# A change to a kernel

A Trainium2 kernel in raw Bass. Each change is traced through the code before it is run; then its result is given, and at the end why.

## The inputs

From the reference program:

~~~python
D_MODEL = 2048
BATCH = 1
SEQ = 256
DEPTH = 2
N_MIXERS = 2
FOX_HEADS = 16
FOX_HEAD_DIM = D_MODEL // FOX_HEADS
RET_HEADS = 8
RET_QK_DIM = D_MODEL // RET_HEADS
RET_V_DIM = 2 * RET_QK_DIM
D_FF = 4 * D_MODEL
Q_BLOCK = 128
RET_CHUNK = 128
RMS_EPS = 1e-6
ROPE_BASE = 10000.0
N_FOX = (DEPTH + 1) // 2
N_RET = DEPTH // 2
kernel_name = "fox_retnet_hybrid_trunk"
_drawn_inputs = setup_inputs
def setup_inputs(seed: int = 0) -> dict:
    key = jax.random.key(seed)
    ks = jax.random.split(key, 24)
    D = D_MODEL
    def w(k, shape, fan_in):
        return jax.random.normal(k, shape, jnp.float32) * (fan_in ** -0.5)
    def gain(k, shape):
        return 1.0 + 0.05 * jax.random.normal(k, shape, jnp.float32)
    fd = FOX_HEADS * FOX_HEAD_DIM
    rk = RET_HEADS * RET_QK_DIM
    rv = RET_HEADS * RET_V_DIM
    return {
        "x": jax.random.normal(ks[0], (BATCH, SEQ, D), jnp.float32),
        "fox_norm": gain(ks[1], (N_FOX, D)),
        "fox_wq": w(ks[2], (N_FOX, D, fd), D),
        "fox_wk": w(ks[3], (N_FOX, D, fd), D),
        "fox_wv": w(ks[4], (N_FOX, D, fd), D),
        "fox_wf": w(ks[5], (N_FOX, D, FOX_HEADS), D),
        "fox_bf": jax.random.uniform(ks[6], (N_FOX, FOX_HEADS), jnp.float32, 1.0, 5.0),
        "fox_wo": w(ks[7], (N_FOX, fd, D), fd),
        "ret_norm": gain(ks[8], (N_RET, D)),
        "ret_wq": w(ks[9], (N_RET, D, rk), D),
        "ret_wk": w(ks[10], (N_RET, D, rk), D),
        "ret_wv": w(ks[11], (N_RET, D, rv), D),
        "ret_wg": w(ks[12], (N_RET, D, rv), D),
        "ret_gn": gain(ks[13], (N_RET, rv)),
        "ret_wo": w(ks[14], (N_RET, rv, D), rv),
        "mlp_norm": gain(ks[15], (DEPTH, D)),
        "mlp_up": w(ks[16], (DEPTH, D, D_FF), D),
        "mlp_down": w(ks[17], (DEPTH, D_FF, D), D_FF),
        "final_norm": gain(ks[18], (D,)),
    }
def setup_inputs(seed=0):
    import zlib
    import numpy as np
    out = dict(_drawn_inputs(seed))
    spreads = {}
    factors = {'ret_gn': 3.155}
    for name, (base, spread) in spreads.items():
        noise = np.random.default_rng([zlib.crc32(name.encode()), seed]).standard_normal(out[name].shape)
        drawn = base * np.exp(spread * noise) if base else spread * noise
        out[name] = __import__('jax').numpy.asarray(drawn.astype(out[name].dtype))
    for name, factor in factors.items():
        out[name] = (out[name] * factor).astype(out[name].dtype)
    return out
~~~

## The kernel

This version passes the check below. Parts that the changes do not touch are left out, as marked.

~~~python
from collections import namedtuple
from contextlib import ExitStack
import concourse.bass as bass
from concourse import mybir
from concourse.alu_op_type import AluOpType as ALU
F32 = mybir.dt.float32
F32R = mybir.dt.float32r
ACT = mybir.ActivationFunctionType
AX_X = mybir.AxisListType.X
P = 128
D = 2048
S = 256
TOKS = S // P
# ... lines 14 to 16 left out
SLOTS = KT // PER_SLOT
SW = PER_SLOT * NB
RAW = 4
QUADS = D // NB
FOX_HEADS, FOX_DIM = 16, 128
HPG = NB // FOX_DIM
GROUPS = FOX_HEADS // HPG
# ... lines 24 to 30 left out
FOX_PAIRS = QUADS // 2
# ... lines 32 to 75 left out
def list_units():
# ... lines 77 to 79 left out
    def add(kind, sums=0, first_bank="acc"):
# ... lines 81 to 96 left out
    sums = X_SUMS_OF_RET - 1
# ... lines 98 to 105 left out
A_SUMS_OF_FOX, X_SUMS_OF_RET, A_SUMS_OF_RET = 1, SUPER + 3, SUPER + 4
# ... lines 107 to 169 left out
        before = [held[p] for p in mine if p in held]
# ... lines 171 to 177 left out
    pieces, first = [], 0
# ... lines 179 to 191 left out
def place_loads():
    places, filled, holds, free_at = {}, {}, {}, {}
    for u in range(len(UNITS)):
        heads, more = of_heads(u), u < FOX_PAIRS or u == wo_unit(1, 1)
        slots = [(heads, r) for r in range(RAW_WIDE if not heads else RAW_LAST if more else RAW)]
# ... lines 197 to 203 left out
        for n in range(loads_of(u)):
            slot = min(slots, key=lambda s: free_at[s])
            first = slot[1] * (SW if heads else WIDE_NB) // NB
# ... lines 207 to 216 left out
GRID = P // TB
# ... lines 218 to 238 left out
DIRECT_TURNS = [at + OF_FOUR for at in MLP_NORM_AT]
GAIN_QUADS = ([], [QUADS - 1], [], range(QUADS))
GAIN_IN = (0, 1, 1, 5)
COPIES = sum((i - 1) % 4 >= 2 for i in range(1, PAIRS - 1))
# ... lines 243 to 254 stand in the diff
        self.off = dict.fromkeys(names, 0)
    def __call__(self, name, more=0):
        base, off = self.base[name], self.off[name] + more
        return off if isinstance(base, int) and base == 0 else base + off
    def up(self, name, by=1):
        self.off[name] += by
    def loop(self, eng, n, body, **per_round):
        before, start = dict(self.base), dict(self.off)
        with eng.Fori(0, n) as i:
            for k, d in per_round.items():
                self.base[k] = i * d + before[k]
            body(i)
        moved = {k: self.off[k] - start[k] for k in self.off if self.off[k] != start[k]}
        assert moved == per_round, (moved, per_round)
        for k, d in per_round.items():
            self.base[k] = before[k]
            self.off[k] = start[k] + n * d
def build_trunk(nc, x, x_t, w_stream, w_wide, gains, gains_t, gn, wf, bf, consts, decay, out):
    with ExitStack() as ctx:
        def sb(name, cols, dt=F32, parts=P):
            return ctx.enter_context(nc.sbuf_tensor(name, [parts, cols], dt))
# ... lines 276 to 279 left out
        h = sb("h", TOKS * D)
        xT_at = nc.sbuf_base
        xT_hi, xT_lo = sb("xT_hi", TOKS * D, F32R), sb("xT_lo", TOKS * D, F32R)
        aT_hi, aT_lo = sb("aT_hi", TOKS * D, F32R), sb("aT_lo", TOKS * D, F32R)
        work_at = nc.sbuf_base
        work = sb("work", RAW * SW + 21 * 256)
        raw, scratch = work[:, 0:RAW * SW], work[:, RAW * SW:]
        w_at = nc.sbuf_base
        w_hi, w_lo = sb("w_hi", (SLOTS + 1) * SW, F32R), sb("w_lo", (SLOTS + 1) * SW, F32R)
        const_at = nc.sbuf_base
        const = sb("const", C_END)
# ... lines 291 to 295 left out
        tail_hi = other_view("tail_hi", SW, F32, w_at + SLOTS * SW * word)
# ... lines 297 to 299 left out
        stage_both, evac_both = sb("stage", TOKS * NB), sb("evac", TOKS * NB)
        stage, evac = ([part[:, t * NB:(t + 1) * NB] for t in range(TOKS)] for part in (stage_both, evac_both))
        wf_split = sb("wf_split", max(WF_COLS + P - 2 * FOX_HEADS, 6 * P), F32R)
        negc_rows = wf_split[:, 0:3 * P]
        negc = wf_split[0:C_ROWS, 0:3 * P]
        pick = wf_split[:, 3 * P:3 * P + HPG]
# ... lines 306 to 312 stand in the diff
        mask = const[:, C_MASK:C_MASK + 3 * P]
        at = [0]
        def cols(n):
# ... lines 316 to 329 left out
        c_group = cols(TOKS * HPG)
# ... lines 331 to 333 left out
        kT, qT = cut(0, HPG * S), cut(1024, HPG * S)
        v_fox = [cut(2048 + t * NB, NB) for t in range(TOKS)]
        probs = [cut(3072 + b * 384, 384) for b in range(2)]
        pT = cut(3840, HPG * 384)
        wf_raw = cut(0, KT * FOX_HEADS)
# ... lines 339 to 345 stand in the diff
        qkT = cut(0, 4 * S)
        ret_sums = cut(1024, 2 * NB)
        ring_tail = [part[:, n * NB:(n + 1) * NB] for part in (tail_hi, tail_lo) for n in range(2)]
# ... lines 349 to 387 left out
        def a_sums_places(more):
            (_, _, hi0, lo0), (_, _, hi1, lo1), (_, _, *rest) = sums_places(X_SUMS_OF_MLP[0] + 1)
            c = slice(2 * P, third) if more else slice(0, 2 * P)
            rest_hi, rest_lo, sums = (part.rearrange("p (k c) -> p k c", c=third)[:, :, c]
                                      for part in (*rest, mlp_sums[:, third:4 * third]))
            return [(mlp_sums[:, c], *((hi1, lo1) if more else (hi0, lo0))), (sums, rest_hi, rest_lo)]
# ... lines 394 to 406 left out
        sc = [bank(f"sc{b}") for b in range(2)]
        mix = [bank(f"mix{b}") for b in range(2)]
        def banks_of(u):
            return (*acc, *sc) if UNITS[u].first_bank == "acc" else (*sc, *acc)
# ... lines 411 to 430 left out
        zeros_set = sem("zeros_set")
# ... lines 432 to 439 left out
        cum_src, cum_done, cum_out = sem("cum_src"), sem("cum_done"), sem("cum_out")
# ... lines 441 to 476 left out
        park = nc.dram_tensor("park", (TURNS, P, TOKS * NB), F32, kind="Internal").ap()
        qk_park = nc.dram_tensor("qk_park", (RET_HEADS, P, TOKS * NB), F32, kind="Internal").ap()
        block = ctx.enter_context(nc.Block())
# ... lines 480 to 489 left out
        def wait_used(eng, u, t):
            unit = UNITS[u]
            if unit.kind == ONE_BLOCK and t == last_tile(u, 0):
                eng.wait_ge(qk_done[1], unit.ones + 1)
# ... lines 494 to 506 left out
        def _(sp):
# ... lines 508 to 511 left out
            def load_xT(piece):
                first, end = XT_PIECES[piece]
                c = slice(KT + first * S if piece else 0, KT + end * S)
                at = KT * FOX_HEADS
# ... lines 516 to 533 left out
            for s in range(SLOTS):
# ... lines 535 to 538 left out
                if s == 1:
                    sp.dma_start(const[:, 0:P], consts[:, 0:P]).then_inc(ident_in, 16)
            sp.dma_start(const[:, P:C_END], consts[:, P:C_END]).then_inc(const_in, 16)
            def load_blocks(first, last, before):
                with sp.Fori(first, last) as b:
                    for s in range(SLOTS):
                        sp.wait_ge(lo_made, b * SLOTS + (s - RAW + 1 - before * SLOTS))
                        sp.dma_start(raw[:, s % RAW * SW:(s % RAW + 1) * SW],
                                     w_stream[bass.ds(b, 1), s].rearrange("o p n -> (o p) n")
# ... lines 548 to 556 left out
            def load_units():
                for u in range(len(UNITS)):
                    for load in range(loads_of(u)):
# ... lines 560 to 567 left out
                        if u < FOX_PAIRS and not taken_from and last >= RAW * UNITS_OF_SLOT:
                            sp.wait_ge(score_done, FOX_HEADS)
# ... lines 570 to 579 left out
                sp.wait_ge(scaled_dve, 2 + n)
                c = slice(n * NB, (n + 1) * NB)
                sp.dma_start(out[P:2 * P, c], y[:, D + n * NB:D + (n + 1) * NB]).then_inc(stored, 16)
            sp.wait_ge(stored, 16 * (1 + QUADS))
# ... lines 584 to 590 stand in the diff
            def wait_last_use_of_x(u):
                pool.wait_ge(w_done, UNITS[u].pairs + 1)
            pool.wait_ge(lo_made, SLOTS)
            pool.dma_start(turn_gains[:, :], gains_t).then_inc(turn_gains_in, 16)
            def turn(n):
# ... lines 596 to 599 left out
                rows = park[n].rearrange("(a c) (b k) -> b c a k", a=GRID, b=GRID)
                for g in range(GRID):
                    pool.dma_start(fetched_to(n)[g * TB:(g + 1) * TB, :].rearrange("p (a k) -> p a k", a=GRID),
                                   rows[g]).then_inc(fetched, 16)
# ... lines 604 to 611 left out
            def turn_qk(hd):
# ... lines 613 to 615 left out
                wait(pool, score_done, FOX_HEADS + hd)
                rows = qk_park[hd].rearrange("(a c) (b k) -> b c a k", a=GRID, b=GRID)
                for g in range(GRID):
                    pool.dma_start(qkT[g * TB:(g + 1) * TB, :].rearrange("p (a k) -> p a k", a=GRID),
                                   rows[g]).then_inc(qk_fetched, 16)
            def head(hd):
# ... lines 622 to 627 left out
                for t in range(TOKS):
                    pool.wait_ge(silu_made[t], hd + 1)
                    pool.tensor_tensor(gate_r[t], gate_r[t], gn_t, ALU.mult).then_inc(gated[t], 1)
# ... lines 631 to 639 left out
        def _(pe):
            T = Tally("block", "tr0", "tr1", "staged0", "staged1", "group", "ret_head")
            def product(lhs, tok, first, last):
                hi_t, lo_t = lhs
                for s in range(first, last):
                    if s == 0:
                        wait(pe, acc_out[tok], T("block"))
                    if tok == 0:
                        pe.wait_ge(lo_made, T("block") * SLOTS + (s + 1))
                    for kk in range(PER_SLOT):
                        kt = s * PER_SLOT + kk
                        x_cols = slice(tok * D + kt * P, tok * D + (kt + 1) * P)
                        w_cols = slot_cols(s, kk)
                        pe.matmul(acc[tok][:, :], hi_t[:, x_cols], w_hi[:, w_cols], start=(kt == 0), stop=False)
                        pe.matmul(acc[tok][:, :], hi_t[:, x_cols], w_lo[:, w_cols], start=False, stop=False)
                        m = pe.matmul(acc[tok][:, :], lo_t[:, x_cols], w_hi[:, w_cols], start=False,
                                      stop=(kt == KT - 1))
                    if s == SLOTS - 1:
                        m.then_inc(acc_done[tok], 1)
                    elif tok == TOKS - 1:
                        m.then_inc(w_used, 1)
            def batch(tok, by_act=False, blocks_ago=0):
# ... lines 662 to 667 left out
                for j in range(NB // P):
                    m = pe.transpose(tr[tok][:, j * P:(j + 1) * P], stage[tok][:, j * P:(j + 1) * P], ident)
                m.then_inc(tr_done[tok], 1)
                T.up(f"tr{tok}")
            def run_block(lhs, mid0, mid1):
                product(lhs, 0, 0, 5)
                mid0()
                product(lhs, 0, 5, 8)
                product(lhs, 1, 0, 4)
                mid1()
                product(lhs, 1, 4, 8)
                T.up("block")
            xT, aT = (xT_hi, xT_lo), (aT_hi, aT_lo)
# ... lines 681 to 706 left out
            def forget_gate():
                pe.wait_ge(wf_made, 1)
                pe.wait_ge(zeros_set, 2)
                z = sc[1][:, 0:S]
                for kt in range(KT):
                    f_cols = slice(kt * 2 * FOX_HEADS, kt * 2 * FOX_HEADS + P)
# ... lines 713 to 717 left out
            def turn_gate():
                pe.wait_ge(gate_out, 1)
                rows = 2 * FOX_HEADS
                for t in range(TOKS):
                    m = pe.transpose(sc[0][:, t * rows:(t + 1) * rows], gate_rows[:, t * P:(t + 1) * P],
# ... lines 723 to 735 stand in the diff
            def scores(j):
                b = sc[j % 2]
                if j == 0:
                    pe.wait_ge(cum_out, T("group") + 1)
                    for t in range(TOKS):
                        pe.wait_ge(tr_out[t], T(f"tr{t}"))
                if j >= 2:
                    pe.wait_ge(score_out, T("group") * HPG + (j - 1))
                ones_at_j = pick[:, j:j + 1].broadcast_to([P, P])
# ... lines 745 to 748 left out
            def transpose_probs(j):
                b = mix[j % 2]
                pe.wait_ge(probs_made, T("group") * HPG + (j + 1))
                if j >= 2:
                    pe.wait_ge(pT_out, T("group") * HPG + (j - 1))
                for part in range(3):
                    m = pe.transpose(b[:, part * P:(part + 1) * P], probs[j % 2][:, part * P:(part + 1) * P], ident)
                m.then_inc(pT_done, 1)
            def mix_values(tok, blocks_ago):
                pe.wait_ge(acc_out[tok], T("block", 1 - blocks_ago))
                pe.wait_ge(pT_out, T("group") * HPG)
                wait(pe, tr_out[tok], T(f"tr{tok}"))
                for j in range(HPG):
# ... lines 762 to 768 left out
                        m = pe.matmul(o, v_fox[1][:, v_cols], pj[:, 2 * P:3 * P], start=False, stop=True)
                m.then_inc(tr_done[tok], 1)
                T.up(f"tr{tok}")
            def k_own():
# ... lines 773 to 781 stand in the diff
                product(xT, 0, 1, 3)
                scores(0)
                product(xT, 0, 3, 5)
# ... lines 785 to 793 stand in the diff
                transpose_probs(2)
                product(xT, 1, 2, 5)
                transpose_probs(3)
                T.up("group")
                product(xT, 1, 5, 7)
                mix_values(0, 0)
                product(xT, 1, 7, 8)
# ... lines 801 to 811 left out
            both_of_slot(acc, 2)
            k_pending()
            turn_gate()
            both_of_slot(acc, 3)
# ... lines 816 to 832 stand in the diff
                pe.matmul(bank[:, :], x_hi, w_hi[:, c], start=start, stop=False, skip_group_check=True)
                pe.matmul(bank[:, :], x_hi, w_lo[:, c], start=False, stop=False, skip_group_check=True)
                return pe.matmul(bank[:, :], x_lo, w_hi[:, c], start=False, stop=stop, skip_group_check=True)
# ... lines 836 to 838 left out
            def s_part(u, which, kk):
                at = (which * (KT_SEVEN if of_heads(u) else KT_WIDE) // 2 + kk) * P
                for first, n, hi_t, lo_t in sums_places(UNITS[u].sums):
# ... lines 842 to 871 left out
            def seven_pair(u, lhs, between, turned=False, after_block=False, heads_done=0):
# ... lines 873 to 876 left out
                pe.wait_ge(s_lo, unit.sums)
# ... lines 878 to 888 left out
                if after_block:
                    pe.wait_ge(qk_out[0], unit.ones)
# ... lines 891 to 897 left out
                for t in range(SEVEN, tiles_of(u)):
                    half, s = (t - SEVEN) // REST, (t - SEVEN) % REST
                    if (half, s) == (1, 0):
                        if after_block:
                            pe.wait_ge(qk_out[1], unit.ones)
# ... lines 903 to 908 left out
            def fill_banks():
                pe.wait_ge(pT_out, FOX_HEADS)
                pe.wait_ge(score_out, FOX_HEADS)
                for bank in (mix[0], *sc):
                    pe.matmul(bank[:, :], xT_hi[:, 0:P], xT_hi[:, 0:NB], start=True, stop=True)
            def wide_pair(u, lhs, heads_done=0, end=False, first_turn=None, more=0):
# ... lines 915 to 928 left out
                pe.wait_ge(s_lo, unit.sums)
# ... lines 930 to 1039 left out
        def _(act):
            T = Tally("block", "tr0", "tr1", "squared", "group", "ret_head", "norm", "p5", "copy0", "copy1")
            def split(first, last, block0=False):
                for s in range(first, last):
                    use = s // RAW + 1
                    if block0:
                        act.wait_ge(raw_in[s % RAW], 16 * use)
                    else:
                        act.wait_ge(raw_in[s % RAW], T("block") * (16 * SLOTS // RAW) + 16 * (SLOTS // RAW + use))
                        if s == SLOTS - 1:
                            act.wait_ge(acc_done[1], T("block", 1))
                        else:
                            act.wait_ge(w_used, T("block") * (SLOTS - 1) + (s + 1))
                    act.activation(w_hi[:, s * SW:(s + 1) * SW], raw[:, s % RAW * SW:(s % RAW + 1) * SW],
                                   ACT.Copy).then_inc(hi_made, 1)
# ... lines 1055 to 1067 left out
            def square(tok, quad, onto=None):
                wait(act, squared, T("squared"))
                act.activation(evac[tok][:, :] if onto is None else onto, h[:, bass.ds(quad * NB + tok * D, NB)], ACT.Square,
                               accum_out=sumsq[:, bass.ds(quad + tok * QUADS, 1)]).then_inc(squared, 1)
# ... lines 1072 to 1120 left out
            def exponentials(j):
                act.wait_ge(score_out, T("group") * HPG + (j + 1))
# ... lines 1123 to 1127 left out
            def probs_T(j):
                act.wait_ge(pT_done, T("group") * HPG + (j + 1))
# ... lines 1130 to 1153 left out
            def group_and_k(g):
                q_and_v(g)
                proj(rstd, kT)
# ... lines 1157 to 1169 left out
            act.activation(gate_l, gate_e, ACT.Ln, bias=1.0).then_inc(gate_ln, 1)
# ... lines 1171 to 1227 left out
            def seed_u(u, heads_done=0):
# ... lines 1229 to 1232 left out
                if u == 0:
                    act.wait_ge(pT_out, FOX_HEADS)
# ... lines 1235 to 1598 left out
        def _(dve):
            T = Tally("block", "hi0", "hi1", "step", "norm", "mixer_norm", "group", "ret_head", "full", "folded")
            def step(ins):
                ins.then_inc(dve_step, 1)
                T.up("step")
                dve.wait_ge(dve_step, T("step"))
            def split(first, last, block0=False):
                for s in range(first, last):
                    dve.wait_ge(hi_made, s + 1 if block0 else T("block") * SLOTS + (SLOTS + s + 1))
                    c = slice(s * SW, (s + 1) * SW)
                    dve.tensor_tensor(w_lo[:, c], raw[:, s % RAW * SW:(s % RAW + 1) * SW],
                                      w_hi[:, c].bitcast(F32), ALU.subtract).then_inc(lo_made, 1)
            def batch_lo(tok, dst_hi, dst_lo, quad):
# ... lines 1612 to 1614 left out
                dve.tensor_tensor(dst_lo[:, c], tr[tok][:, :], dst_hi[:, c].bitcast(F32),
                                  ALU.subtract).then_inc(tr_out[tok], 1)
            def gained(tok, quad):
                n = T("norm") - 1
                dve.tensor_tensor(stage[tok][:, :], h[:, quad * NB + tok * D:(quad + 1) * NB + tok * D],
                                  gain_places[n][quad], ALU.mult).then_inc(staged[tok], 1)
            def mean_squares():
# ... lines 1622 to 1624 left out
                dve.tensor_scalar(mean_eps, mean_sq, 1.0 / D, EPS, ALU.mult, ALU.add).then_inc(mean_made, 1)
                dve.wait_ge(mean_made, T("norm"))
            def norm_for_mixer():
# ... lines 1628 to 1630 left out
                step(dve.reciprocal(rstd, root))
                dve.tensor_scalar(rstd_q, rstd, FOX_DIM ** -0.5, None, ALU.mult).then_inc(norm_made, 1)
            def norm_for_mlp():
                mean_squares()
                step(dve.reciprocal(inv_ms, mean_eps))
            def x_lo(kt):
# ... lines 1637 to 1639 left out
                dve.scalar_tensor_tensor(lo_cols, in_toks(xT_raw[:, kt * S:(kt + 1) * S]), gain_cols[:, kt:kt + 1],
                                         hi_cols.bitcast(F32), ALU.mult, ALU.subtract).then_inc(xT_made, 1)
# ... lines 1642 to 1644 left out
            dve.tensor_tensor(w_lo[:, 0:NB], raw[:, 0:NB], w_hi[:, 0:NB].bitcast(F32),
                              ALU.subtract).then_inc(half_made, 1)
            x_lo(1)
            dve.wait_ge(hi_made, 1)
            dve.tensor_tensor(w_lo[:, NB:SW], raw[:, NB:SW], w_hi[:, NB:SW].bitcast(F32),
                              ALU.subtract).then_inc(lo_made, 1)
            for s in range(1, SLOTS):
                x_lo(2 * s)
                split(s, s + 1, block0=True)
# ... lines 1654 to 1657 left out
            dve.tensor_tensor(wf_lo, wf_raw.rearrange("p (k h) -> p k h", k=KT), wf_hi.bitcast(F32),
                              ALU.subtract).then_inc(wf_made, 1)
            split(0, 2)
            norm_for_mixer()
            split(2, 4)
            def masked(j):
                head = T("group") * HPG
                b, p, s_bank = 2 * (j % 2), probs[j % 2], sc[j % 2]
# ... lines 1666 to 1668 left out
                dve.scalar_tensor_tensor(p[:, 0:P], s_bank[:, 0:P], c_group[:, j:j + 1], mask[:, 0:P],
                                         ALU.add, ALU.add)
                step(dve.scalar_tensor_tensor(p[:, P:3 * P], s_bank[:, P:3 * P], c_group[:, HPG + j:HPG + j + 1],
                                              mask[:, P:3 * P], ALU.add, ALU.add))
# ... lines 1673 to 1675 left out
            def normalised(j):
                b, p = 2 * (j % 2), probs[j % 2]
                dve.wait_ge(exp_made, T("group") * HPG + (j + 1))
                step(dve.reciprocal(row_inv[:, b:b + 2], row_sum[:, b:b + 2]))
                dve.tensor_scalar(p[:, 0:P], p[:, 0:P], row_inv[:, b:b + 1], None, ALU.mult)
                dve.tensor_scalar(p[:, P:3 * P], p[:, P:3 * P], row_inv[:, b + 1:b + 2], None,
                                  ALU.mult).then_inc(probs_made, 1)
            def k_part():
                split(0, 8)
                T.up("block")
            def gate_rows_out():
                dve.wait_ge(gate_done, 1)
                dve.tensor_copy(gate_rows, sc[1][0:2 * FOX_HEADS, 0:S]).then_inc(gate_out, 1)
            def log_sigmoid():
# ... lines 1690 to 1692 left out
                step(dve.tensor_copy(gate_parts, sc[0][:, 0:TOKS * 2 * FOX_HEADS]))
                parts = gate_parts.rearrange("p (t c h) -> p t c h", t=TOKS, c=2)
                step(dve.tensor_tensor(gate_z.rearrange("p (t h) -> p t h", t=TOKS), parts[:, :, 0, :],
                                       parts[:, :, 1, :], ALU.add))
                for t in range(TOKS):
                    f_cols = slice(t * FOX_HEADS, (t + 1) * FOX_HEADS)
                    step(dve.scalar_tensor_tensor(gate_z[:, f_cols], gate_z[:, f_cols], rstd[:, t:t + 1], bias_f,
                                                  ALU.mult, ALU.add))
# ... lines 1701 to 1707 stand in the diff
                a21, a22 = parts[0][:, 0:pair], parts[0][:, pair:2 * pair]
                T.up("full")
                dve.wait_ge(full_out, T("full"))
                step(dve.tensor_tensor(s[S1], a21, a22, ALU.subtract))
                step(dve.tensor_tensor(s[S2], a11, s[S1], ALU.subtract))
                dve.tensor_tensor(s[S3], a11, a21, ALU.subtract)
# ... lines 1714 to 1734 stand in the diff
                masked(0)
                normalised(0)
                masked(1)
                normalised(1)
                masked(2)
# ... lines 1740 to 1746 stand in the diff
                if not sums:
                    batch_lo(0, aT_hi, aT_lo, g)
                split(4, 8)
                T.up("block")
                T.up("group")
                if sums:
# ... lines 1753 to 1755 left out
            def group_and_k(g):
                q_and_v(g)
                k_part()
            split(4, 5)
            gate_rows_out()
            split(5, 8)
# ... lines 1762 to 1772 stand in the diff
                    ins = dve.tensor_tensor(lo_t, sums[:, first:first + n], hi_t.bitcast(F32), ALU.subtract)
                ins.then_inc(s_lo, 1)
            def a_sums_low(n):
                dve.wait_ge(s_hi, n)
                for sums, hi_t, lo_t in a_sums_places(False):
                    ins = dve.tensor_tensor(lo_t, sums, hi_t.bitcast(F32), ALU.subtract)
                ins.then_inc(s_lo, 1)
            def more_sums_low(n):
                dve.wait_ge(more_hi, n)
                for sums, hi_t, lo_t in a_sums_places(True):
                    ins = dve.tensor_tensor(lo_t, sums, hi_t.bitcast(F32), ALU.subtract)
                ins.then_inc(more_lo, 1)
            def lo(u, t):
                dve.wait_ge(mlp_hi, tile_count(u, t))
                src = mlp_raw(u, load_of(u, t))
                for first, place, n in pieces_of(u, t):
                    c = ring_cols(place, n)
                    ins = dve.tensor_tensor(w_lo[:, c], src[:, first * NB:(first + n) * NB], w_hi[:, c].bitcast(F32),
                                            ALU.subtract)
# ... lines 1792 to 1794 left out
            def fold(tok, quad, part, scaled=True):
                if scaled:
                    ins = dve.scalar_tensor_tensor(h_quad(tok, quad), part, inv_ms[:, tok:tok + 1], h_quad(tok, quad),
                                                   ALU.mult, ALU.add)
                else:
                    ins = dve.tensor_tensor(h_quad(tok, quad), part, h_quad(tok, quad), ALU.add)
                ins.then_inc(folded, 1)
                T.up("folded")
            def add_bank(tok, quad, bank, done, out, count, scaled=True):
                dve.wait_ge(done, count)
                dve.wait_ge(folded, T("folded"))
                if scaled:
                    ins = dve.scalar_tensor_tensor(h_quad(tok, quad), bank[:, :], inv_ms[:, tok:tok + 1],
                                                   h_quad(tok, quad), ALU.mult, ALU.add)
                else:
                    ins = dve.tensor_tensor(h_quad(tok, quad), bank[:, :], h_quad(tok, quad), ALU.add)
                ins.then_inc(out, 1)
            def add_copy(tok, quad, out, count, scaled=True):
                dve.wait_ge(out, count)
                if scaled:
                    ins = dve.scalar_tensor_tensor(h_quad(tok, quad), tr[tok], inv_ms[:, tok:tok + 1], h_quad(tok, quad),
                                                   ALU.mult, ALU.add)
                else:
                    ins = dve.tensor_tensor(h_quad(tok, quad), tr[tok], h_quad(tok, quad), ALU.add)
# ... lines 1819 to 1841 left out
            def turn_lo(n, dst_hi, dst_lo, quad):
                dve.wait_ge(turn_hi_made, n + 1 - sum(k < n for k in DIRECT_TURNS))
                dve.tensor_tensor(in_toks_and_tiles(dst_lo, quad), fetched_tiles(n),
                                  in_toks_and_tiles(dst_hi, quad).bitcast(F32), ALU.subtract).then_inc(turn_out, 1)
            def turn_columns_lo(n, dst_hi, dst_lo, quad):
                for j in range(NB // P):
                    kt = 2 * DIRECT_TURNS.index(n) * KT + quad * NB // P + j
                    dve.wait_ge(column_hi, DIRECT_TURNS.index(n) * (NB // P) + j + 1)
                    for t in range(TOKS):
                        ins = dve.scalar_tensor_tensor(in_toks_and_tiles(dst_lo, quad)[:, t, j], fetched_tiles(n)[:, t, j],
# ... lines 1852 to 1855 left out
            def turned_sums(n):
# ... lines 1857 to 1863 left out
                dve.tensor_tensor(s[S4], a12, s[S2], ALU.subtract).then_inc(s_made, 1)
            def wide_sums(n, quad, made=s_made):
# ... lines 1866 to 1873 left out
                dve.tensor_tensor(s[S4], a12, s[S2], ALU.add).then_inc(made, 1)
            def sum_to(dst, bank, part, done, out, count):
                dve.wait_ge(done, count)
                dve.tensor_tensor(dst, bank[:, :], part, ALU.add).then_inc(out, 1)
            def low_v(hd, tok, src):
                dve.wait_ge(v_hi_made[tok], hd + 1)
                dve.scalar_tensor_tensor(v_lo[tok], src, rstd[:, tok:tok + 1], v_hi[tok].bitcast(F32),
                                         ALU.mult, ALU.subtract).then_inc((x_out, v_low_made)[tok], 1)
# ... lines 1882 to 1887 left out
            def mean_of_o(hd):
                dve.wait_ge(gsq, TOKS * (hd + 1))
                dve.tensor_scalar(gmean, gsum, 1.0 / RET_V, EPS, ALU.mult, ALU.add).then_inc(gmean_made, 1)
# ... lines 1891 to 1897 left out
            def gated_out(hd, tok):
                dve.wait_ge(gated[tok], hd + 1)
                dve.wait_ge(o_out, TOKS * (hd + 1))
                dve.tensor_tensor(stage[tok][:, :], evac[tok][:, :], gate_r[tok], ALU.mult).then_inc(staged[tok], 1)
            def u_part(u, parts):
                wait_used(dve, u, TAU2)
                dve.wait_ge(t1_out, UNITS[u].sevens + 1)
                dve.tensor_tensor(parts[1], parts[0], mix[0][:, :], ALU.subtract).then_inc(u_made, 1)
            def v_part(u, parts):
                wait_used(dve, u, TAU1)
                dve.wait_ge(u_made, UNITS[u].sevens + 1)
                dve.tensor_tensor(parts[2], mix[1][:, :], parts[1], ALU.subtract).then_inc(v_made, 1)
            def g_part(u, parts):
                dve.wait_ge(p7_out, UNITS[u].sevens + 1)
                dve.wait_ge(v_made, UNITS[u].sevens + 1)
                dve.tensor_tensor(parts[3], parts[2], parts[3], ALU.subtract).then_inc(g_made, 1)
            def seed_e(u):
# ... lines 1915 to 1918 left out
                dve.tensor_tensor(banks_of(u)[2][:, :], p5[:, :], mix[0][:, :],
                                  ALU.add if sign_of(u) < 0 else ALU.subtract).then_inc(e_seeded, 1)
            def seed_w(u):
# ... lines 1922 to 1924 left out
                dve.tensor_tensor(w[:, :], p5[:, :], z[:, :], ALU.subtract).then_inc(w_seeded, 1)
# ... lines 1926 to 1928 left out
            def tau1(u):
# ... lines 1930 to 1932 left out
                dve.tensor_tensor(r11, r11, r12, ALU.add).then_inc(sum_made, 1)
            def tau3(u):
                r12, r22 = (mlp_raw(u, load) for load in (1, 2))
                wait_landed(dve, u, 2)
                dve.tensor_tensor(r12, r12, r22, ALU.add).then_inc(sum_made, 1)
            def tau13(u):
                r11, r12, r22 = (mlp_raw(u, load) for load in range(3))
                wait_landed(dve, u, 1)
                dve.tensor_tensor(r11, r11, r12, ALU.add).then_inc(sum_made, 1)
                wait_landed(dve, u, 2)
                dve.tensor_tensor(r12, r12, r22, ALU.add).then_inc(sum_made, 1)
            def tau2(u):
                r11, r22 = mlp_raw(u, 0), mlp_raw(u, 2)
                wait_whole(u, 1)
                dve.tensor_tensor(r11, r11, r22, ALU.add).then_inc(sum_made, 1)
            def tau4(u):
# ... lines 1949 to 1951 left out
                dve.tensor_tensor(r11, r11, r21, ALU.add).then_inc(sum_made, 1)
# ... lines 1953 to 2163 left out
            def rotated(hd, tok):
# ... lines 2165 to 2175 left out
                dve.tensor_tensor(o[:, :, 1, :], r[2], r[3], ALU.add).then_inc(rotated_made, 1)
# ... lines 2177 to 2180 left out
            def decayed(hd):
                dve.wait_ge(score_done, FOX_HEADS + hd + 1)
# ... lines 2183 to 2185 left out
                dve.tensor_tensor(inner_lo, inner, inner_hi.bitcast(F32), ALU.subtract).then_inc(inner_made, 1)
# ... lines 2187 to 2304 left out
            dve.tensor_scalar(mean_eps_tok, mean_tok, 1.0 / D, EPS, ALU.mult, ALU.add).then_inc(mean_made, 1)
            for t in range(TOKS):
# ... lines 2307 to 2314 left out
                for c in pieces:
                    dve.tensor_scalar(y[:, c], y[:, c], rstd_tok[:, col], None, ALU.mult).then_inc(scaled_dve, 1)
def weight_stream(fox_wk, fox_wq, fox_wv, fox_wo, ret_wq, ret_wk, ret_wv, ret_wg, ret_wo, mlp_up, mlp_down):
# ... lines 2318 to 2346 left out
    for g in range(GROUPS):
# ... lines 2348 to 2369 left out
def shape_constants():
    import numpy as np
    table = np.zeros((P, C_END), np.float32)
    i = np.arange(P)
    table[:, C_ID:C_ID + P] = np.eye(P)
    table[:, C_TRI:C_TRI + P] = i[:, None] <= i[None, :]
    table[:, C_ONE:C_ONE + P] = 1.0
    diagonal = np.where(i[None, :] <= i[:, None], 0.0, MASKED)
    table[:, C_MASK:C_MASK + P] = diagonal
    table[:, C_MASK + 2 * P:C_MASK + 3 * P] = diagonal
    half = RET_QK // 2
    inv = np.float32(10000.0) ** (-np.arange(half, dtype=np.float32) / np.float32(half))
    for t in range(TOKS):
# ... lines 2383 to 2390 stand in the diff
    for hd in range(RET_HEADS):
        same = np.where(diff >= 0, np.exp(log_gamma[hd] * np.maximum(diff, 0.0)), 0.0) * RET_QK ** -0.5
        decay[hd, :, 0:P] = same
        decay[hd, :, P:2 * P] = np.exp(log_gamma[hd] * (diff + P)) * RET_QK ** -0.5
        decay[hd, :, 2 * P:] = same
    return table, decay
def kernel(x, fox_norm, fox_wq, fox_wk, fox_wv, fox_wf, fox_bf, fox_wo, ret_norm, ret_wq, ret_wk, ret_wv,
# ... lines 2398 to 2402 left out
    rows = lambda v: np.broadcast_to(a(v)[..., None, :], a(v).shape[:-1] + (P, a(v).shape[-1]))
    table, decay = shape_constants()
# ... lines 2405 to 2407 left out
    arrays = {
# ... lines 2409 to 2413 left out
        "gains": np.ascontiguousarray(np.stack([
            rows(mlp_norm)[0], rows(ret_norm)[0], rows(mlp_norm)[1], rows(final_norm)])),
        "gains_t": np.ascontiguousarray(np.concatenate(
            [a(v).reshape(KT, P).T for v in (a(mlp_norm)[0], a(ret_norm)[0], a(mlp_norm)[1])], axis=1)),
        "gn": np.ascontiguousarray(rows(a(ret_gn)[0].reshape(RET_HEADS, RET_V))),
        "wf": np.ascontiguousarray(a(fox_wf)[0].reshape(KT, P, FOX_HEADS).transpose(1, 0, 2).reshape(P, -1)),
        "bf": np.ascontiguousarray(rows(fox_bf)[0]),
        "consts": table,
# ... lines 2422 to 2424 left out
    ins = [nc.dram_tensor(f"in_{n}", v.shape, F32, kind="ExternalInput").ap() for n, v in arrays.items()]
# ... lines 2426 to 2429 left out
~~~

## The check

Each version is built for the chip and then run in the instruction-level simulator with its race detector on. The run must end, and the outputs must be finite and agree with the reference within bounds. A version can fail by a data race, a semaphore race, a deadlock, NaN or inf, wrong values, a read of memory that it has not written, or a refusal by the build. The simulator fills memory that was never written with NaN and refuses most reads of bytes that still belong to an earlier tile.

## Change 1, to the kernel above

~~~diff
--- before.py
+++ after.py
@@ -243,12 +243,11 @@
 C_ID, C_TRI, C_ONE, C_MASK = 0, P, 2 * P, 3 * P
 C_COS = C_MASK + 3 * P
 C_SIN = C_COS + TOKS * P
-C_PICK = C_SIN + TOKS * P
-C_END = C_PICK + HPG
+C_END = C_SIN + TOKS * P
 XT_PIECES = ((0, 4), (4, 8), (8, 12), (12, 16))
 WARM = 8
 LO_ROW = 32
-C_ROWS = LO_ROW + HPG
+C_ROWS = 2 * LO_ROW
 class Tally:
     def __init__(self, *names):
         self.base = dict.fromkeys(names, 0)
@@ -306,7 +305,8 @@
         stat = sb("stat", 56)
         junk = sb("junk", NB)
         turn_gains = sb("turn_gains", 3 * KT)
-        log_f_group = sb("log_f_group", TOKS * C_ROWS)
+        log_f_rows = sb("log_f_rows", TOKS * LO_ROW)
+        c_all = sb("c_all", TOKS * FOX_HEADS)
         ident = const[:, C_ID:C_ID + P]
         tri = const[:, C_TRI:C_TRI + P]
         ones = const[:, C_ONE:C_ONE + P]
@@ -339,7 +339,6 @@
         gate_z, gate_a, gate_e, gate_l, gate_m = (cut(3840 + 32 * n, 32) for n in range(5))
         gate_parts = cut(4096, TOKS * 2 * FOX_HEADS)
         gate_rows = scratch[0:2 * FOX_HEADS, 4352:4352 + S]
-        log_f = sb("log_f", TOKS * FOX_HEADS)
         bias_f = cut(4672, FOX_HEADS)
         gain_cols = cut(KT * FOX_HEADS, KT)
         xT_raw = cut(KT * FOX_HEADS + KT, KT * S)
@@ -584,7 +583,7 @@
         @block.gpsimd
         def _(pool):
             pool.memset(wf_split[:, WF_COLS:].bitcast(F32), 0.0).then_inc(zeros_set, 1)
-            pool.memset(log_f_group[:, :], 0.0).then_inc(zeros_set, 1)
+            pool.memset(log_f_rows[:, :], 0.0).then_inc(zeros_set, 1)
             def load_gain(n):
                 for quad in GAIN_QUADS[n]:
                     pool.dma_start(gain_places[n][quad], gains[n, :, quad * NB:(quad + 1) * NB]).then_inc(gain_in, 16)
@@ -723,13 +722,14 @@
                                      ident[0:rows, 0:rows])
                 m.then_inc(gate_turned, 1)
             def cumulate():
-                pe.wait_ge(cum_src, T("group") + 1)
-                rows = [log_f_group[:, t * C_ROWS:(t + 1) * C_ROWS] for t in range(TOKS)]
-                f = [r[:, 0:HPG] for r in rows]
+                pe.wait_ge(cum_src, 1)
+                f = [log_f_rows[:, t * LO_ROW:t * LO_ROW + FOX_HEADS] for t in range(TOKS)]
+                rows = [log_f_rows[:, t * LO_ROW:(t + 1) * LO_ROW].unsqueeze(1).broadcast_to([P, 2, LO_ROW])
+                        for t in range(TOKS)]
                 c = sc[0]
-                pe.matmul(c[:, 0:HPG], tri, f[0], start=True, stop=True)
-                pe.matmul(c[:, HPG:2 * HPG], ones, f[0], start=True, stop=False)
-                pe.matmul(c[:, HPG:2 * HPG], tri, f[1], start=False, stop=True)
+                pe.matmul(c[:, 0:FOX_HEADS], tri, f[0], start=True, stop=True)
+                pe.matmul(c[:, FOX_HEADS:2 * FOX_HEADS], ones, f[0], start=True, stop=False)
+                pe.matmul(c[:, FOX_HEADS:2 * FOX_HEADS], tri, f[1], start=False, stop=True)
                 pe.matmul(c[0:C_ROWS, P:2 * P], rows[0], tri, start=True, stop=True)
                 pe.matmul(c[0:C_ROWS, 2 * P:3 * P], rows[0], ones, start=True, stop=False)
                 pe.matmul(c[0:C_ROWS, 2 * P:3 * P], rows[1], tri, start=False, stop=True).then_inc(cum_done, 1)
@@ -773,9 +773,6 @@
                 batch(0, by_act=True)
             def k_pending():
                 batch(1, by_act=True, blocks_ago=1)
-            def q_own_and_cum():
-                k_own()
-                cumulate()
             def v_block():
                 product(xT, 0, 0, 1)
                 k_pending()
@@ -785,9 +782,8 @@
                 scores(1)
                 product(xT, 0, 5, 6)
                 transpose_probs(0)
-                product(xT, 0, 6, 7)
                 scores(2)
-                product(xT, 0, 7, 8)
+                product(xT, 0, 6, 8)
                 transpose_probs(1)
                 scores(3)
                 product(xT, 1, 0, 2)
@@ -816,17 +812,18 @@
             product(xT, 0, 4, 8)
             pe.wait_ge(const_in, 16)
             product(xT, 1, 4, 6)
-            q_own_and_cum()
+            k_own()
+            cumulate()
             product(xT, 1, 6, 8)
             T.up("block")
             def group_and_k(i):
-                run_block(xT, k_pending, q_own_and_cum)
+                run_block(xT, k_pending, k_own)
                 v_block()
                 run_block(xT, mix_pending, k_own)
             v_block()
             run_block(xT, mix_pending, k_own)
             T.loop(pe, GROUPS - 2, group_and_k, block=3, tr0=3, tr1=3, group=1)
-            run_block(xT, k_pending, q_own_and_cum)
+            run_block(xT, k_pending, k_own)
             v_block()
             def products(bank, x_hi, x_lo, place, start=False, stop=False):
                 c = ring_cols(place)
@@ -1701,7 +1698,10 @@
                 dve.scalar_tensor_tensor(gate_a, gate_z, -1.0, gate_z, ALU.mult, ALU.max).then_inc(gate_zed, 1)
                 step(dve.tensor_scalar(gate_m, gate_z, 0.0, None, ALU.min))
                 dve.wait_ge(gate_ln, 1)
-                step(dve.tensor_tensor(log_f[:, :], gate_m, gate_l, ALU.subtract))
+                rows = log_f_rows[:, :].rearrange("p (t r) -> p t r", t=TOKS)
+                parts_of_log_f = (g.rearrange("p (t h) -> p t h", t=TOKS) for g in (gate_m, gate_l))
+                dve.wait_ge(zeros_set, 2)
+                dve.tensor_tensor(rows[:, :, 0:FOX_HEADS], *parts_of_log_f, ALU.subtract).then_inc(cum_src, 1)
             def s_sums(dst_hi, dst_lo, sums, parts):
                 pair, s = KT_SEVEN // 2 * P, [sums[:, k * 2 * P:(k + 1) * 2 * P] for k in range(4)]
                 a11, a12 = tr[0][:, 0:pair], tr[0][:, pair:2 * pair]
@@ -1714,21 +1714,25 @@
                 dve.tensor_tensor(s[S4], a12, s[S2], ALU.subtract).then_inc(s_made, 1)
                 batch_lo(1, dst_hi, dst_lo, 0)
                 batch_lo(0, dst_hi, dst_lo, 0)
-            def scores_of_group(g):
-                f_group = log_f_group[:, :].rearrange("p (t r) -> p t r", t=TOKS)
-                f = log_f[:, :].rearrange("p (t h) -> p t h", t=TOKS)[:, :, bass.ds(g * HPG, HPG)]
-                dve.tensor_copy(f_group[:, :, 0:HPG], f)
-                dve.tensor_copy(f_group[:, :, LO_ROW:C_ROWS], f).then_inc(cum_src, 1)
-                split(0, 4)
-                dve.wait_ge(cum_done, T("group", 1))
-                dve.tensor_copy(c_group, sc[0][:, 0:TOKS * HPG])
+            def sums_of_gates():
+                dve.wait_ge(cum_done, 1)
+                dve.tensor_copy(c_all[:, :], sc[0][:, 0:TOKS * FOX_HEADS])
                 dve.tensor_scalar(negc[:, P:3 * P], sc[0][0:C_ROWS, P:3 * P], -1.0, None, ALU.mult)
                 step(dve.tensor_scalar(negc[:, 0:P], sc[0][0:C_ROWS, P:2 * P], -1.0, None, ALU.mult))
                 low = slice(LO_ROW, C_ROWS)
                 dve.scalar_tensor_tensor(negc[low, P:3 * P], sc[0][low, P:3 * P], -1.0, negc[low, P:3 * P].bitcast(F32),
                                          ALU.mult, ALU.subtract)
-                dve.scalar_tensor_tensor(negc[low, 0:P], sc[0][low, P:2 * P], -1.0, negc[low, 0:P].bitcast(F32),
-                                         ALU.mult, ALU.subtract).then_inc(cum_out, 1)
+                step(dve.scalar_tensor_tensor(negc[low, 0:P], sc[0][low, P:2 * P], -1.0, negc[low, 0:P].bitcast(F32),
+                                              ALU.mult, ALU.subtract))
+            def scores_of_group(g, first=False):
+                heads = bass.ds(g * HPG, HPG)
+                split(0, 4)
+                if first:
+                    sums_of_gates()
+                dve.tensor_copy(c_group.rearrange("p (t h) -> p t h", t=TOKS),
+                                c_all[:, :].rearrange("p (t h) -> p t h", t=TOKS)[:, :, heads])
+                dve.tensor_tensor(pick, ident[:, heads], ident[:, bass.ds(g * HPG + LO_ROW, HPG)],
+                                  ALU.add).then_inc(cum_out, 1)
                 dve.wait_ge(cum_out, T("group", 1))
                 split(4, 8)
                 T.up("block")
@@ -1740,7 +1744,7 @@
                 normalised(2)
                 masked(3)
             def q_and_v(g, sums=False):
-                scores_of_group(g)
+                scores_of_group(g, first=sums)
                 split(0, 1)
                 normalised(3)
                 split(1, 4)
@@ -1762,11 +1766,9 @@
             T.up("block")
             log_sigmoid()
             dve.wait_ge(const_in, 16)
-            dve.wait_ge(zeros_set, 2)
-            dve.tensor_copy(pick, const[:, C_PICK:C_PICK + HPG])
             q_and_v(0, sums=True)
             k_part()
-            T.loop(dve, GROUPS - 2, lambda g: group_and_k(g + 1), block=3, hi0=1, hi1=1, step=2 * HPG + 1, group=1)
+            T.loop(dve, GROUPS - 2, lambda g: group_and_k(g + 1), block=3, hi0=1, hi1=1, step=2 * HPG, group=1)
             def s_low(count, sums=mlp_sums):
                 dve.wait_ge(s_hi, count)
                 for first, n, hi_t, lo_t in sums_places(count):
@@ -2383,8 +2385,6 @@
         angle = (np.float32(t * P) + i.astype(np.float32))[:, None] * inv[None, :]
         table[:, C_COS + t * P:C_COS + (t + 1) * P] = np.cos(angle)
         table[:, C_SIN + t * P:C_SIN + (t + 1) * P] = np.sin(angle)
-    table[i[:HPG], C_PICK + i[:HPG]] = 1.0
-    table[LO_ROW + i[:HPG], C_PICK + i[:HPG]] = 1.0
     log_gamma = np.log1p(-np.exp2(-5.0 - np.arange(RET_HEADS, dtype=np.float64)))
     diff = (i[None, :] - i[:, None]).astype(np.float64)
     decay = np.zeros((RET_HEADS, P, 3 * P), np.float32)
~~~

### Trace

1. Hunks in order.
   - Constants: `C_PICK` goes, `C_END` shrinks by HPG = 4, `C_ROWS` goes from 36 to 64.
   - Buffers: `log_f_group` (72 columns) and `log_f` (32) become `log_f_rows` (64) and `c_all` (32).
   - Pool: the second memset targets `log_f_rows`.
   - `cumulate`: waits `cum_src` for 1, covers all 16 heads, in bank `sc[0]`.
   - PE: `q_own_and_cum` goes, `cumulate()` runs once, and `v_block` moves `scores(2)` ahead of product slot 6.
   - `log_sigmoid`: writes `log_f_rows` and increments `cum_src`.
   - DVE: `sums_of_gates` runs for group 0; each group copies `c_group` and builds `pick`. The loop's `step` count goes from 9 to 8.
   - The host table loses its pick columns.

2. Space and table. The const table loses 4 columns. The other buffers go from 104 to 96 columns, so the total shrinks. `table` is allocated as `(P, C_END)` and the load is `const[:, P:C_END]`, so both ends follow. No printed line names `C_PICK`, `log_f` or `log_f_group` any longer.

3. Values of `cumulate`. `log_f_rows` is [128, 2 x 32]. Heads fill columns 0..15 of each half, and columns 16..31 stay zero from the memset. `rows[t]` repeats 32 columns twice, giving a 64-column stationary operand: heads at 0..15 and 32..47, zeros elsewhere. Output `c[0:64, P:2P]` therefore has head h at partitions h and 32+h. Columns 0:16 and 16:32 of `c` hold the token sums of tiles 0 and 1. The step-0 repeat lies in a free dimension of an SBUF operand; partitions come from dim 0 alone, as the Trainium skill's SBUF page requires. `pick` is already a zero-step broadcast in the old code.

4. Accumulation flags in `sc[0]`. Does a later `start=True` spoil an open sum? The Trainium skill's PSUM page says such a matmul clears the written bits of the whole bank in its quadrants. The order is: 0:16 start and stop; 16:32 start, then accumulate and stop; P:2P start and stop; 2P:3P start, then accumulate. Each sum is closed before the next start, so only the bits of finished sums are cleared.

5. Writer of `log_f_rows`. DVE does `dve.wait_ge(zeros_set, 2)` before the subtract, so both memsets are finished. `gate_m` was stepped, and `gate_l` is covered by `gate_ln`. The generator unpacks into two [128, 2, 16] inputs matching `rows[:, :, 0:FOX_HEADS]`. The increment on that instruction takes `cum_src` to 1, which is the value `cumulate` needs. Its own `step` is gone, but the next use of the result is on PE, behind `cum_src`. Scratch `gate_m` at 3968 is later covered by `pT`, whose writers come after `cum_done`, `cum_out` and the scores.

6. Bank `sc[0]` before `cumulate`. The gate's turned values there were read by `step(dve.tensor_copy(gate_parts, ...))`, which precedes the `cum_src` increment. After it, `scores(0)` waits `cum_out` for 1, issued behind all `sums_of_gates` reads. The bank is free both times.

7. `sums_of_gates`. `cum_done` reaches 1. The `c_all` copy is followed by two `step` calls, so its data has landed before the `c_group` copy reads it. `negc` is 64 rows. The low part is partitions 32..63, starting on a quadrant in both PSUM and SBUF. It first holds the rounded negative, and the stepped write lands before the subtract reads it. One PSUM input each, which the skill allows. Rows 16..31 and 48..63 become zero.

8. `pick` values. For g = 0, column j has ones at rows j and 32+j. For g = 3, `bass.ds(44, 4)` is the last range, inside the 128-column identity, with ones at rows 12+j and 44+j. These are the hi and lo rows of head 4g+j. What lies in `negc_rows` 64..127? Old gate weights from `wf_split` columns 0..383, finite and multiplied by zero; formerly rows 36..127 held the same. No NaN comes from there.

9. Does DVE read `ident` before it has landed? `ident` is columns 0:P, loaded under `ident_in`, while the printed DVE wait is `const_in`, which covers columns P on. PE uses `ident` in `turn_gate` for the transposes whose result DVE copies from `sc[0]` in `log_sigmoid`. A DVE instruction that consumes that transpose is behind PE's use of the identity, so the chain ident load, PE, `gate_turned`, DVE orders it. The exact waits (1690 to 1692, and PE's on `ident_in`) are left out, but those accesses are unchanged. The link through `cum_done` also follows PE's transposes.

10. Is `pick` rewritten while PE still reads it? For g = 1, DVE has passed `masked(3)` and `normalised(3)` of group 0; these consume the result of `scores(3)`, the last reader of the old `pick`. PE's `scores(0)` of group 1 then waits `cum_out >= 2`. Middle trip g = 2 needs 3; last g = 3 needs 4. DVE gives exactly one increment per group. `c_group` is overwritten after `masked(3)`'s stepped reads on the same engine.

11. First write of `pick`, columns 384..387. These lie in the gate weights' range, read by `forget_gate`. `gate_rows_out` waits `gate_done` earlier on DVE, so that read is past. The memset covers `WF_COLS` (512) on, away from `pick`.

12. Removed waits. `cumulate` in groups 1..3 used to hold PE on `cum_src` and DVE on `cum_done`. What did they protect? `sc[0]` between groups: now `scores(0)` writes it after `cum_out = g+1`, behind the previous `masked(2)`. `sc[1]` likewise follows `masked(3)`. `negc` is no longer rewritten, so no new hazard with its readers exists.

13. Progress. Group 0: DVE does `split(0, 4)`, then waits `cum_done`. PE needs only `cum_src`, given earlier, and has finished `product(xT, 1, 4, 6)`, by which point slots 0..5 are released; the old order was the same. Later groups: `scores(0)` sits after slots 0..2, and DVE issues `cum_out` after `split(0, 4)`, which needs no score. No cycle appears.

14. `v_block` reorder. `scores(2)` waits `score_out` for 4g+1. `transpose_probs(0)` before it already waits `probs_made` 4g+1, made after `masked(0)`. `product(xT, 0, 6, 8)` covers slots 6 and 7 once; `split(4, 8)` precedes the masks. The accumulation in `acc[0]` is unbroken.

15. Loop tally. Printed steps per group: four in `masked`, four in `normalised`, so 8 = 2 * HPG; the old 9 held the `negc` step. The two extra steps of group 0 occur outside the loop. PE's loop counts stay `block=3, group=1`.

16. `first=sums`: the printed `sums=True` call is group 0. The last group's call is left out.

17. Forecast: no fault stands. The riskiest new access is the per-group rewrite of `pick`, closed by `masked(3)` before it and `pe.wait_ge(cum_out, T("group") + 1)` after it. The remaining doubt is the three-dimensional broadcast stationary operand at the build. A pass is expected.

Verdict before the run: it passes the check (chance of passing: 86 in 100).

### Result

The version was refused by the build.

~~~text
AssertionError: matmul: the stationary operand (lhsT) lowers to [[64, 128], [0, 2], [1, 32]], which must be a [K, M] pattern with exactly one free dimension (got 3 dims including the partition dim); slice or rearrange lhsT so its free dims merge (the compiler back end: "RHS AP can only have one free dimension")
  line 2427, in kernel: build_trunk(nc, *ins, out)
  line 638, in build_trunk: @block.tensor
  line 816, in _: cumulate()
  line 733, in cumulate: pe.matmul(c[0:C_ROWS, P:2 * P], rows[0], tri, start=True, stop=True)
~~~

## Trying a fix

The message refuses the left operand of the first `rows` product in `cumulate`: `[[64, 128], [0, 2], [1, 32]]` is 128 partitions at the 64-column row of `log_f_rows`, then two free dimensions, a repeat of step 0 and a run of 32. They cannot merge, and a stationary operand may have only one. The change's `unsqueeze(1).broadcast_to([P, 2, LO_ROW])` set this off; both `rows[0]` and `rows[1]` have it. Step 17 only doubted it. The repair can supply heads at columns h and 32 + h in one plain run. If the 64 columns hold f0, f1, f0, f1 in blocks of 16, the 48 columns from 16t are such a run for tile t, so no space is added. The middle 16 output rows become finite sums that `pick` multiplies by zero. The one-column broadcast of `pick` passed before.

~~~diff
--- before.py
+++ after.py
@@ -248,5 +248,5 @@
 WARM = 8
 LO_ROW = 32
-C_ROWS = 2 * LO_ROW
+C_ROWS = LO_ROW + FOX_HEADS
 class Tally:
     def __init__(self, *names):
@@ -724,7 +724,6 @@
             def cumulate():
                 pe.wait_ge(cum_src, 1)
-                f = [log_f_rows[:, t * LO_ROW:t * LO_ROW + FOX_HEADS] for t in range(TOKS)]
-                rows = [log_f_rows[:, t * LO_ROW:(t + 1) * LO_ROW].unsqueeze(1).broadcast_to([P, 2, LO_ROW])
-                        for t in range(TOKS)]
+                f = [log_f_rows[:, t * FOX_HEADS:(t + 1) * FOX_HEADS] for t in range(TOKS)]
+                rows = [log_f_rows[:, t * FOX_HEADS:t * FOX_HEADS + C_ROWS] for t in range(TOKS)]
                 c = sc[0]
                 pe.matmul(c[:, 0:FOX_HEADS], tri, f[0], start=True, stop=True)
@@ -1699,8 +1698,7 @@
                 step(dve.tensor_scalar(gate_m, gate_z, 0.0, None, ALU.min))
                 dve.wait_ge(gate_ln, 1)
-                rows = log_f_rows[:, :].rearrange("p (t r) -> p t r", t=TOKS)
-                parts_of_log_f = (g.rearrange("p (t h) -> p t h", t=TOKS) for g in (gate_m, gate_l))
                 dve.wait_ge(zeros_set, 2)
-                dve.tensor_tensor(rows[:, :, 0:FOX_HEADS], *parts_of_log_f, ALU.subtract).then_inc(cum_src, 1)
+                dve.tensor_tensor(log_f_rows[:, 0:LO_ROW], gate_m, gate_l, ALU.subtract)
+                dve.tensor_tensor(log_f_rows[:, LO_ROW:2 * LO_ROW], gate_m, gate_l, ALU.subtract).then_inc(cum_src, 1)
             def s_sums(dst_hi, dst_lo, sums, parts):
                 pair, s = KT_SEVEN // 2 * P, [sums[:, k * 2 * P:(k + 1) * 2 * P] for k in range(4)]
~~~

Each stationary operand is now 48 adjacent columns, ending at 48 and 64, inside the unchanged 64-column buffer. The increment sits on the later of two in-order Vector writes, as the old group copies had it. `negc` has 48 rows, its low part 32..47, and the last group's `pick` reaches row 47. The new risk is the nonzero rows 16..31, finite and unpicked. A fault behind the refusal, such as the Vector reads of `ident`, remains possible. Chance of passing: 85 in 100.

The patched version passed the check.

The run confirms that 48-column slices build and give values within bounds; the patched version was not run on a chip. The patch cures the fault: the build gets a legal operand. It keeps the single `cumulate`. The price is one more small subtract, and rows 16..31 of `negc` are no longer zero. The memset of `log_f_rows` is now fully overwritten, though `zeros_set` still counts it. One 48-column row per tile, with the heads stored twice and zeros between them, would also give a legal operand, in a wider buffer of 96 columns.

## Why change 1 failed

The rule that decides the case comes from the message: `lhsT` must be a [K, M] pattern with exactly one free dimension. Two free dimensions that both have a count above 1 merge only where the outer step equals the inner count times the inner step. Before the change, the second copy of the heads was stored in `log_f_group` by its own `tensor_copy`, so each stationary operand was a plain slice.

On a chip. The build refuses this version, so no program exists and nothing reaches a chip.

The trace in hindsight. Step 3 went wrong: "The step-0 repeat lies in a free dimension of an SBUF operand; partitions come from dim 0 alone". That partition rule was satisfied, but it does not say how many free dimensions `lhsT` may have. The step then closed legality by comparison: "`pick` is already a zero-step broadcast in the old code". The comparison fails on the printed lines. `pick[:, j:j + 1].broadcast_to([P, P])` has one free dimension, of step 0; `broadcast_to([P, 2, LO_ROW])` has two. The removed slice `log_f_group[:, t * C_ROWS:(t + 1) * C_ROWS]` and its two `tensor_copy` calls were the place to stop.

Step 3 described "zeros elsewhere" correctly for this version, but the scores do not need them. The patched version passed with finite sums in output rows 16..31, since `pick` has zeros there; those rows need only be finite.

Step 17 named "the three-dimensional broadcast stationary operand at the build" as a doubt, yet forecast a pass without writing out its steps and counts.

Step 4 left the final `rows[1]` matmul's stop unmentioned; its conclusion is unaffected.

To carry over. When a change replaces a stored copy by a broadcast view used as a matmul's `lhsT`, write out its [step, count] pairs and check that the free dimensions merge into one; a step-0 repeat in front of a run of several columns does not merge.
